# A change to a kernel

A Trainium2 kernel in Tile. Each change is traced through the code before it is run; then its result is given, and at the end why.

## The inputs

From the reference program:

~~~python
D_MODEL = 1024
BATCH = 1
SEQ = 256
DEPTH = 2
CHUNK = 64
MEM_LEN = 256
Q_BLOCK = 128
RMS_EPS = 1e-6
NEG_INF = -1e30
FOX_HEAD_DIM = 64
FOX_HEADS = (D_MODEL // 2) // FOX_HEAD_DIM
DIFF_QK_DIM = 64
DIFF_V_DIM = 2 * DIFF_QK_DIM
DIFF_HEADS = (D_MODEL // 2) // DIFF_V_DIM
ATTN_IN_WIDTH = 3 * FOX_HEADS * FOX_HEAD_DIM + FOX_HEADS + DIFF_HEADS * (4 * DIFF_QK_DIM + DIFF_V_DIM)
MLSTM_HEADS = 4
MLSTM_V_DIM = D_MODEL // MLSTM_HEADS
MLSTM_QK_DIM = MLSTM_V_DIM // 2
MLSTM_CONV = 4
MLSTM_IN_WIDTH = 2 * MLSTM_HEADS * MLSTM_QK_DIM + 2 * MLSTM_HEADS * MLSTM_V_DIM + 2 * MLSTM_HEADS
XATTN_HEADS = 4
XATTN_HEAD_DIM = D_MODEL // XATTN_HEADS
D_FF = 256 * math.ceil(8 * D_MODEL / 3 / 256)
FFN_CONV = 3
N_EVEN = (DEPTH + 1) // 2
N_ODD = DEPTH // 2
GRID_W = 64
CTX_LEN = 256
ROPE_BASE = 10000.0
EPS = 1e-6
MLA_HEADS = 8
MLA_NOPE = 64
MLA_ROPE = 32
MLA_QK = MLA_NOPE + MLA_ROPE
MLA_V = 64
MLA_Q_RANK = 384
MLA_KV_RANK = 256
GQA_HEADS = 8
GQA_KV_HEADS = 2
def setup_inputs(seed=0):
    out = dict(first_inputs(seed))
    for name, value in second_inputs(seed + 1).items():
        if name != "x":
            out[name + "_2"] = value
    return out
def setup_inputs(seed=0):
    import zlib
    import numpy as np
    out = dict(_drawn_inputs(seed))
    spreads = {}
    factors = {'mix_norm': 2.738,
     'xattn_norm': 8.0,
     'mem_norm': 8.0,
     'ffn_norm': 3.289,
     'diff_lk1': 8.0,
     'diff_lq2': 8.0,
     'diff_subln': 5.982,
     'mlstm_b_i': 64.0,
     'mlstm_head_norm': 8.0,
     'ffn_conv_b': 3.367,
     'final_norm': 2.994,
     'ctx_2': 3.317,
     'b_mod_2': 4.074,
     'g_norm1_2': 8.0,
     'g_norm2_2': 6.572,
     'g_cq_2': 8.0,
     'g_ckv_2': 8.0,
     'g_qn_mla_2': 8.0,
     'g_kn_mla_2': 8.0,
     'g_qn_gqa_2': 8.0,
     'g_kn_gqa_2': 8.0,
     'conv_b_2': 8.0}
    for name, (base, spread) in spreads.items():
        noise = np.random.default_rng([zlib.crc32(name.encode()), seed]).standard_normal(out[name].shape)
        drawn = base * np.exp(spread * noise) if base else spread * noise
        out[name] = __import__('jax').numpy.asarray(drawn.astype(out[name].dtype))
    for name, factor in factors.items():
        out[name] = (out[name] * factor).astype(out[name].dtype)
    return out
~~~

## The kernel

This version passes the check below. Parts that the changes do not touch are left out, as marked.

~~~python
import math
from contextlib import ExitStack
from itertools import islice
import concourse.bass as bass
import concourse.tile as tile
from concourse import mybir
F32 = mybir.dt.float32
F32R = mybir.dt.float32r
AF = mybir.ActivationFunctionType
ALU = mybir.AluOpType
AX = mybir.AxisListType
PSUM = bass.MemoryType.PSUM
P = 128
D = 1024
T = 256
FF = 2816
NF = FF // P
NEG = -1e30
EPS = 1e-6
SLOTS, RAWS, SPLITS = 25, 5, 4
ORDER = "NbbbbGQbbKBGVbVVVVOQbOOOQAAAA", "NGQBGKVVQOFOVQVVOAAAOA"
JOB = "at", "at", "mm", "ao"
MERGE = "10F2", "210"
FILL = (1, 0, 0, 0, 0), (4, 0, 0, 1, 0), 0, (5, 0, 0, 0, 0), (5, 1, 0, 1, 0)
BANKS = {"mm": 2, "acc": 2, "at": 2, "tp": 1, "ao": 1}
ROLES = {n: (r.split()[0], k) for r, k in {
    "diag": 3, "junk": 1, "ev": 3, "e y2 u": 4, "pt gg y": 3, "th e1 zq yb fg dr": 3, "sq lg gr mr xs": 2,
    "rb": 1, "qg qm km kg krj ra rb gt mh lamj": 4}.items() for n in r.split()}
class Xt:
    def __init__(self, hi, lo):
        self.hi, self.lo = hi, lo
class Net:
    def __init__(self, ctx, tc, a, out, taps=None):
        self.tc, self.nc, self.a, self.out, self.taps = tc, tc.nc, a, out, taps
        self.ctx = ctx
        self.res = self.pool("res", 1)
        self.sp = self.pool("small", 3)
        self.rawp = self.pool("raw", RAWS)
        self.hlp = self.pool("hl", SPLITS)
        self.ap = self.pool("act", SLOTS)
        self.banks = {t: self.pool(t, n, space=PSUM) for t, n in BANKS.items()}
        self.cp = self.pool("const", 1)
# ... lines 43 to 46 left out
    def pool(self, name, bufs, **k):
        return self.ctx.enter_context(self.tc.tile_pool(name=name, bufs=bufs, **k))
    def use(self, a, b):
        self.alias = {"A": a, "B": b}
    def fill(self, n):
        for _ in range(int(n)):
            next(self.spare, None)
    def tick(self, n=1):
        for _ in range(int(n)):
            next(self.side, None)
    def tap(self, name, t):
        if self.taps is not None and name in self.taps:
            self.nc.sync.dma_start(out=self.taps[name], in_=t)
    def slot(self, shape, dt=F32, name="s", tag="s"):
        return self.ap.tile(shape, dt, name=name, tag=tag, bufs=SLOTS if tag == "s" else 8)
    def work(self, shape, name, dt=F32):
        tag, bufs = ROLES[name]
        return self.wp.tile(shape, dt, name=name, tag=tag, bufs=bufs)
    def small(self, n, name):
        return self.sp.tile([P, n], F32, name=name, tag=f"{name}{n}")
    def bank(self, shape, tag="mm"):
        tag = self.alias.get(tag, tag)
        return self.banks[tag].tile(shape, F32, name=tag, tag=tag)
    def load(self, name, shape, pool=None, src=None, tag=None):
        t = (pool or self.cp).tile(shape, F32, name=name, tag=tag or name)
        self.nc.sync.dma_start(out=t, in_=self.a[name] if src is None else src)
        return t
    def stream(self, name, run=0, short=0):
        return Stream(self, self.a[name], run, short)
    def split(self, src, hi, lo):
        self.nc.scalar.copy(out=hi, in_=src)
        self.nc.vector.tensor_sub(out=lo, in0=src, in1=hi.bitcast(F32))
    def mm3(self, ps, whi, wlo, xhi, xlo, first, last):
        m = self.nc.tensor.matmul
        m(ps, whi, xhi, start=first, stop=False)
        m(ps, whi, xlo, start=False, stop=False)
        m(ps, wlo, xhi, start=False, stop=last)
    def mm3t(self, ps, xhi, xlo, whi, wlo, first, last):
        m = self.nc.tensor.matmul
        m(ps, xhi, whi, start=first, stop=False)
        m(ps, xhi, wlo, start=False, stop=False)
        m(ps, xlo, whi, start=False, stop=last)
    def feat(self, ps, st, ft, x, kt=8):
        hi, lo = st.unit(ft * kt // 8)
        o = (ft * kt % 8) * P
        for k in range(kt):
            w = slice(o + k * P, o + k * P + P)
            self.mm3(ps, hi[:, w], lo[:, w], x[k].hi, x[k].lo, k == 0, k == kt - 1)
    def feats(self, ps, st, ft, xs):
        for i, x in enumerate(xs):
            self.feat(ps[:, i * T:i * T + T], st, ft, x)
    def feat2(self, ps, st, ft, x, along):
        if not along:
            for s in range(2):
                self.feat(ps[:, s], st, ft + s, x)
            return
        us = [st.unit(ft), st.unit(ft + 1)]
        for k in range(8):
            w = slice(k * P, k * P + P)
            for s, (hi, lo) in enumerate(us):
                self.mm3(ps[:, s], hi[:, w], lo[:, w], x[k].hi, x[k].lo, k + s == 0, k + s == 8)
    def feat_pairs(self, st, n, x, emit, base=0):
        for j in range(n // 2):
            ps = self.bank([P, 2, T])
            self.feat2(ps, st, base + 2 * j, x, base + j == 0)
            emit(j, ps)
    def tok(self, st, base, x, nt, emit, width=256, per=4, wide=False, tag="acc", last=False):
        if last:
            us = [st.unit(base + i) for i in range((len(x) + per - 1) // per)]
            for t in range(nt):
                ps, s = self.bank([P, 1, width], tag), slice(t * P, t * P + P)
                for k, v in enumerate(x):
                    hi, lo = us[k // per]
                    w = slice((k % per) * width, (k % per) * width + width)
# ... lines 121 to 124 left out
        ps = [self.bank([P, b, width], tag) for _ in range(nt // b)]
        for k, v in enumerate(x):
            hi, lo = st.unit(base + k // per)
            w = slice((k % per) * width, (k % per) * width + width)
# ... lines 129 to 134 left out
    def new_sums(self, name="ss"):
        ss = self.res.tile([P, 2, 5], F32, name=name, tag=name)
        self.nc.gpsimd.memset(ss[:, :, 4], D * EPS)
        return ss
    def sumsq(self, x, ss, c, ts=(0, 1)):
        for t in ts:
            junk = self.work([P, T], "junk", mybir.dt.bfloat16)
            self.nc.scalar.activation(out=junk, in_=x[:, t, T * c:T * c + T], func=AF.Square, accum_out=ss[:, t, c:c + 1])
    def power(self, out, in_):
        n = in_.shape[-1]
        self.nc.gpsimd.tensor_tensor(out=out, in0=in_, in1=self.mhalf[:, :n], op=ALU.pow)
    def new_xt(self, tag="xt"):
        r = []
        for k in range(8):
            t = self.slot([P, 2, T], F32R, tag, tag)
            if tag == "s":
                self.nc.gpsimd.memset(t[:, 0, :1].bitcast(F32), 0.0)
            r.append(Xt(t[:, 0], t[:, 1]))
        return r
    def joint_xt(self):
        return [Xt(self.slot([P, 512], F32R, "xt", "xt"), self.slot([P, 512], F32R, "xc", "xc")) for _ in range(8)]
    def rstd(self, ss):
        v, r = self.small(2, "nv"), self.small(2, "nr")
        self.nc.vector.tensor_reduce(out=v, in_=ss, axis=AX.X, op=ALU.add)
        self.power(r, v)
        return r
    def begin(self, gain=None):
        self.ss, self.ngain = self.new_sums(), gain
        if gain is not None:
            self.nxt = self.new_xt()
    def chunk(self, c, tag="mm", sums=True):
        nc = self.nc
        if self.ngain is not None:
            ps = self.bank([P, 2, T], tag)
            for i in range(2):
                for t in range(2):
                    nc.tensor.transpose(ps[:, i, t * P:t * P + P], self.x[:, t, T * c + P * i:T * c + P * i + P], self.ident)
            for i in range(2):
                f = 2 * c + i
                self.evac(ps[:, i], self.nxt[f], self.ngain[:, f:f + 1])
        if sums:
            self.sumsq(self.x, self.ss, c)
    def scales(self):
        nc = self.nc
        r = self.rstd(self.ss)
        ps = self.bank([P, T], "tp")
        for t in range(2):
            nc.tensor.matmul(ps[:, t * P:t * P + P], self.one.to_broadcast([P, P]), self.diag(r[:, t:t + 1]), start=True, stop=True)
        rb = self.work([P, T], "rb")
        nc.scalar.copy(out=rb, in_=ps)
        return r, rb.unsqueeze(1).to_broadcast([P, 2, T])
    def rstd1(self, ss, t):
        v, r = self.small(1, "nv"), self.small(1, "nr")
        self.nc.vector.tensor_reduce(out=v, in_=ss[:, t], axis=AX.X, op=ALU.add)
        self.power(r, v)
        return r
    def diag(self, r):
        d = self.work([P, P], "diag")
        self.nc.vector.tensor_scalar(out=d, in0=self.ident, scalar1=r, scalar2=None, op0=ALU.mult)
        return d
    def norm(self, x, ss, gain, shift=None, dst=None):
# ... lines 196 to 208 left out
    def evac(self, ps, d, scale=None, shift=None):
        nc = self.nc
        if shift is not None:
            w = self.work([P, ps.shape[-1]], "ev")
            nc.vector.tensor_scalar(out=w, in0=ps, scalar1=scale, scalar2=shift, op0=ALU.mult, op1=ALU.add)
            nc.scalar.copy(out=d.hi, in_=w)
            nc.vector.tensor_sub(out=d.lo, in0=w, in1=d.hi.bitcast(F32))
        elif scale is not None:
            nc.scalar.activation(out=d.hi, in_=ps, func=AF.Identity, scale=scale)
            nc.vector.scalar_tensor_tensor(out=d.lo, in0=ps, scalar=scale, in1=d.hi.bitcast(F32), op0=ALU.mult, op1=ALU.subtract)
        else:
            nc.scalar.copy(out=d.hi, in_=ps)
            nc.vector.tensor_sub(out=d.lo, in0=ps, in1=d.hi.bitcast(F32))
    def setup(self):
        nc, a = self.nc, self.a
        self.x = self.res.tile([P, 2, D], F32, name="x")
        self.ident = self.load("ident", [P, P], self.res)
# ... lines 226 to 228 left out
        self.mhalf = self.res.tile([P, 16], F32, name="mhalf")
        nc.gpsimd.memset(self.mhalf, -0.5)
        nc.vector.tensor_scalar(out=self.gains, in0=self.gains, scalar1=32.0, scalar2=None, op0=ALU.mult)
        self.one = self.res.tile([P, 1], F32, name="one")
# ... lines 233 to 244 left out
    def masks(self):
        self.tri = self.load("tri", [P, 2, T])
        self.mcausal = self.load("mcausal", [P, 384])
        self.mchunk = self.load("mchunk", [P, 384])
    def sums(self, x, name):
        ss = self.new_sums(name)
        for c in range(4):
            self.sumsq(x, ss, c)
        return ss
    def row(self, i, n):
        return self.ident[:n, i:i + 1].to_broadcast([n, P])
    def add_res(self, c, final=True, job=None):
        def f(s, ps):
            d = self.x[:, s:s + 1, T * c:T * c + T] if job else self.x[:, :, T * c:T * c + T]
            self.nc.vector.tensor_add(out=d, in0=ps, in1=d)
            if job:
                self.sumsq(self.x, self.ss, c, (s,))
                job.part(s)
            elif final:
                self.chunk(c)
        return f
# ... lines 266 to 269 left out
        mx, nb, sm = self.small(n, "mx"), self.small(n, "nb"), self.small(n, "sm")
# ... lines 271 to 280 left out
    def log_sigmoid(self, z, n):
        nc = self.nc
        e, lo = self.small(n, "lse"), self.small(n, "lsl")
        nc.scalar.activation(out=e, in_=z, func=AF.Abs)
        nc.scalar.activation(out=e, in_=e, func=AF.Exp, scale=-1.0)
        nc.scalar.activation(out=e, in_=e, func=AF.Ln, bias=1.0)
        nc.vector.scalar_tensor_tensor(out=lo, in0=z, scalar=0.0, in1=e, op0=ALU.min, op1=ALU.subtract)
        return lo
    def first_tok(self, wname, xt, r, bias):
        v, z = self.slot([P, 2, T], name="v"), self.small(16, "z").rearrange("p (t h) -> p t h", t=2)
        def f(t, ps):
            self.nc.vector.scalar_tensor_tensor(out=z[:, t], in0=ps[:, 0, T:], scalar=r[:, t:t + 1], in1=bias, op0=ALU.mult, op1=ALU.add)
            self.nc.scalar.activation(out=v[:, t], in_=ps[:, 0, :T], func=AF.Identity, scale=r[:, t:t + 1])
        self.tok(self.stream(wname), 0, xt, 2, f, width=264, per=2, wide=True)
        return v, z
    def scaled(self, out, ps, r):
        self.nc.scalar.activation(out=out[:, 0], in_=ps[:, 0], func=AF.Identity, scale=r[:, 0:1])
        self.nc.vector.tensor_scalar(out=out[:, 1], in0=ps[:, 1], scalar1=r[:, 1:2], scalar2=None, op0=ALU.mult)
    def mixer0(self, *fill):
# ... lines 300 to 303 left out
        sf, sv = self.stream("w_qk"), self.stream("w_v")
        def vout(c):
            def f(s, ps):
                v[c] = self.slot([P, 2, T], name="v")
                self.scaled(v[c], ps, r)
            return f
        qk = {}
        def qkout(j, ps):
            qk[j] = self.slot([P, 2, T], name="qk")
            nc.vector.tensor_tensor(out=qk[j], in0=ps, in1=rb, op=ALU.mult)
        def group(g):
            for c in (2 * g, 2 * g + 1)[g == 0:]:
                self.tok(sv, 2 * c - 2, xt, 2, vout(c))
            self.feat_pairs(sf, 8, xt, lambda j, ps: qkout(4 * g + j, ps), base=8 * g)
# ... lines 318 to 323 left out
        fneg = self.cp.tile([8, T], F32, name="fneg", tag="row")
        nc.vector.tensor_scalar(out=fneg, in0=fps, scalar1=-8.0, scalar2=None, op0=ALU.mult)
        frow = self.dram.tile([8, T], F32, name="frow", tag="frow")
        nc.sync.dma_start(out=frow, in_=fneg)
        fm = [self.cp.tile([P, 4, 384], F32, name="fm", tag=f"fm{g}") for g in range(2)]
# ... lines 329 to 343 left out
        nlam = self.cp.tile([P, 1], F32, name="nlam")
# ... lines 345 to 349 left out
        def operand():
            t = self.slot([P, 2, T], F32R)
            o.append(Xt(t[:, 0], t[:, 1]))
            return o[-1]
# ... lines 354 to 411 left out
    def project(self, wname, o, fill, job=None):
        st = self.stream(wname)
        self.fill(fill[0])
        for c in range(4):
            last = job is not None and c == 3
            self.tok(st, 2 * c, o, 2, self.add_res(c, job=job if last else None), last=last)
            self.fill(fill[c + 1])
    def mem_setup(self):
        self.mem = self.res.tile([P, 2, D], F32, name="mem", tag="second")
        for t in range(2):
            self.nc.sync.dma_start(out=self.mem[:, t], in_=self.a["mem"][t])
        self.mss = self.sums(self.mem, "mss")
# ... lines 424 to 428 left out
        def kout(j, ps):
            t = self.slot([P, 2, T], name="mk")
            nc.scalar.copy(out=t, in_=ps)
            k.append(t)
        def vout(t, ps):
            s = self.slot([P, 2, T], name="mv")
            nc.vector.tensor_copy(out=s, in_=ps)
            v.append(s)
# ... lines 437 to 454 left out
        def qout(j, ps):
            q[j] = self.slot([P, 2, T], name="xq")
            nc.scalar.copy(out=q[j], in_=ps)
# ... lines 458 to 485 left out
    def ffn1(self, l, fill):
        nc = self.nc
        xt = self.job.done(self.gains[:, 4 * l + 3])
        cw = self.wp.tile([P, 44, 4], F32, name="cw", tag="cw", bufs=1)
# ... lines 490 to 518 left out
    def mixer1(self, *fill):
# ... lines 520 to 530 left out
        bt = self.cp.tile([P, 2, 4], F32, name="bt")
        ct = self.cp.tile([P, 2, 4], F32, name="ct")
# ... lines 533 to 537 left out
        crow = self.cp.tile([4, T], F32, name="crow", tag="row")
# ... lines 539 to 557 left out
        nm, en = (self.cp.tile([P, 4, 2], F32, name=n) for n in ("nm", "en"))
# ... lines 559 to 573 left out
        v, og = [v0], []
        def vout(t, ps):
            s = self.slot([P, 2, T], name="v")
            self.scaled(s, ps, r)
            v.append(s)
        def gout(t, ps):
            s = self.slot([P, 2, T], name="og")
            for i in range(2):
                nc.scalar.activation(out=s[:, i], in_=ps[:, i], func=AF.Tanh, scale=rh[:, i:i + 1])
            nc.vector.tensor_scalar(out=s, in0=s, scalar1=1.0, scalar2=None, op0=ALU.add)
            og.append(s)
# ... lines 585 to 630 left out
    def modulation(self, l):
        nc = self.nc
        if l == 0:
# ... lines 634 to 638 left out
            self.cs = self.res.tile([P, 8, 32], F32, name="cs")
            nc.gpsimd.memset(self.cs, 0.0)
            nc.vector.tensor_scalar(out=self.cs[:, :, :2], in0=th3, scalar1=0.5, scalar2=None, op0=ALU.mult)
        gates = self.dram.tile([2, 2, 2, 512], F32, name="gates", tag=f"gates{l}")
        cols = {part: self.res.tile([P, 2, 8], F32, name="mc", tag=f"mc{l}{part}") for part in (0, 1, 3, 4)}
        return (cols, gates), self.mod_steps(l, cols, gates)
    def mod_steps(self, l, cols, gates):
        nc = self.nc
        for c3 in range(3):
# ... lines 648 to 650 left out
            for k in range(8):
                for half in range(2):
                    raw = self.rawp.tile([P, 2, 512], F32, name="raw", tag="raw")
# ... lines 654 to 679 left out
    def gate_rows(self, gates, i, streams):
        g = {}
        for s in streams:
            for h in range(2):
                g[s, h] = self.work([P, 512], "gt")
                self.nc.sync.dma_start(out=g[s, h], in_=gates[i, h, s].unsqueeze(0).to_broadcast([P, 512]))
        return g
    def ctx_setup(self):
        self.xc = self.res.tile([P, 2, D], F32, name="xc", tag="second")
        for t in range(2):
            self.nc.sync.dma_start(out=self.xc[:, t], in_=self.a["ctx"][t])
        self.ssc = self.sums(self.xc, "ssc")
        self.rope = self.load("rope", [P, 2, 2, 96], tag="mcausal")
    def rope_table(self, t, g):
        nc = self.nc
        n = g.shape[-1]
        w = n // 2
        r = self.rope[:, :, :, 0:32] if n == 32 else self.rope[:, :, :, 32:96]
        bc = lambda v: v.unsqueeze(1).to_broadcast([P, 2, v.shape[-1]])
        nc.vector.tensor_tensor(out=t[:, 0], in0=r[:, 0], in1=bc(g), op=ALU.mult)
        nc.vector.tensor_tensor(out=t[:, 1, :, :w], in0=r[:, 1, :, :w], in1=bc(g[:, w:]), op=ALU.mult)
        nc.vector.tensor_tensor(out=t[:, 1, :, w:], in0=r[:, 1, :, w:], in1=bc(g[:, :w]), op=ALU.mult)
        return t
    def rotate(self, v, tab):
        nc = self.nc
        _, q, m, n = v.shape
        w = n // 2
        a, b = self.work([P, q, m, n], "ra"), self.work([P, q, m, n], "rb")
        bc = lambda u: u.unsqueeze(2).to_broadcast([P, q, m, u.shape[-1]])
        nc.gpsimd.tensor_tensor(out=a, in0=v, in1=bc(tab[:, 0]), op=ALU.mult)
        nc.vector.tensor_tensor(out=b[:, :, :, :w], in0=v[:, :, :, w:], in1=bc(tab[:, 1, :, :w]), op=ALU.mult)
        nc.vector.tensor_tensor(out=b[:, :, :, w:], in0=v[:, :, :, :w], in1=bc(tab[:, 1, :, w:]), op=ALU.mult)
        nc.vector.tensor_tensor(out=v, in0=a, in1=b, op=ALU.add)
    def take(self, out, ps):
        self.nc.scalar.copy(out=out, in_=ps)
    def head_rstd(self, vs, eps, scale=None, extra=None):
        nc = self.nc
        _, q, m, n = vs[0].shape
# ... lines 718 to 730 left out
    def wide(self, w=512):
        if w == T:
            t = self.slot([P, 2, T], F32R, "hl")
            return Xt(t[:, 0], t[:, 1])
        return Xt(self.slot([P, 512], F32R, "wh"), self.slot([P, 512], F32R, "wl"))
    def part(self, xs, s):
        return [Xt(v.hi[:, s * T:s * T + T], v.lo[:, s * T:s * T + T]) for v in xs]
    def heads_t(self, k, gain, tag="s"):
        nc = self.nc
        tp = self.bank([P, 4, P], "B")
        for h in range(4):
            nc.tensor.transpose(tp[:96, h], k[:, h], self.ident)
        d = self.slot([P, 4, P], name="kq", tag=tag)[:96]
        nc.scalar.activation(out=d, in_=tp[:96], func=AF.Identity, scale=gain)
        return d
    def latent(self, n, base, sf, x, gc, eps, name):
# ... lines 747 to 756 left out
        sm = self.bank([P, 2], "B")
# ... lines 758 to 760 left out
        v, r = self.small(2, "lv"), self.cp.tile([P, 2], F32, name=name, tag=name)
# ... lines 762 to 764 left out
    def layer2_start(self, l, mod):
        nc = self.nc
        L = Layer()
        L.l, (L.cols, L.gates) = l, mod
        gb = self.load("g_rows", [P, 320], src=self.a[f"g_rows{l}"], tag="mchunk")
        L.gc = self.load("g_cols", [P, 9], src=self.a[f"g_cols{l}"])
# ... lines 771 to 774 left out
        L.gr = self.cp.tile([P, 2], F32, name="gr", tag="gr")
        nc.vector.tensor_copy(out=L.gr, in_=gc[:, 0:2])
        nc.gpsimd.memset(L.gr[64:96], 1.0)
        tm = self.cp.tile([P, 2, 2, 2, 32], F32, name="tm", tag="tm")
        tg = self.cp.tile([P, 2, 2, 2, 64], F32, name="tg", tag="tri")
        L.tkm, L.tqm = (self.rope_table(tm[:, i], g[:, 64:]) for i, g in enumerate((gkm, gqm)))
        L.tkg, L.tqg = (self.rope_table(tg[:, i], g) for i, g in enumerate((gkg, gqg)))
        L.kr, L.kx, L.rk, L.rq, L.x = {}, {}, {}, {}, {}
        L.kt, L.v, L.qt, L.ktg, L.vg, L.qtg = {}, {}, {}, {}, {}, {}
        L.om, L.og = {}, {}
        L.qtag = ("s", "xc")[l]
        return L
    def norm1(self, L, s):
        to = L.cols[1][:, s], L.cols[0][:, s], self.new_xt(("xc", "xt")[s])
        L.x[s] = self.jobs[s].done(*to) if s in self.jobs else self.norm(self.xc, self.ssc, *to)
    def kv_grouped(self, L, s):
        nc, gc = self.nc, L.gc
        kv = self.slot([P, 2, 2, P], name="kvg")
        L.ktg[s], L.vg[s] = kv[:, 0], kv[:, 1]
        L.kr[s] = kr = self.cp.tile([P, 2, 1, 32], F32, name="kr", tag=f"kr{s}")
        L.kx[s] = kx = self.cp.tile([P, 2], F32, name="kx", tag=f"kx{s}")
        def f(t, ps):
            nc.vector.tensor_copy(out=L.vg[s][:, t], in_=ps[:, 0, 160:288])
            nc.scalar.copy(out=kr[:, t, 0], in_=ps[:, 0, 0:32])
            j = self.work([P, 32], "krj")
            nc.scalar.activation(out=j, in_=kr[:, t, 0], func=AF.Square, accum_out=kx[:, t:t + 1])
            if s and t:
                self.rotate(kr, L.tkm)
            k = self.work([P, 1, 2, 64], "kg")
            self.take(k, ps[:, :, 32:160].rearrange("p t (m n) -> p t m n", n=64))
            r = self.head_rstd([k], 64 * EPS)
            nc.vector.tensor_tensor(out=k, in0=k, in1=r.unsqueeze(3).to_broadcast([P, 1, 2, 64]), op=ALU.mult)
            if s:
                self.rotate(k, L.tkg[:, :, t:t + 1])
            tp = self.bank([P, P], "B")
            nc.tensor.transpose(tp, k.rearrange("p t m n -> p (t m n)"), self.ident)
            if s:
                nc.scalar.copy(out=L.ktg[s][:, t], in_=tp)
            else:
                nc.scalar.activation(out=L.ktg[s][:, t], in_=tp, func=AF.Identity, scale=gc[:, 2:3])
        self.tok(self.stream(f"w_a{L.l}"), 0, L.x[s], 2, f, width=288, per=2, wide=True, tag="A")
    def q_grouped(self, L, s):
        nc = self.nc
        def gout(c):
            def f(i, ps):
# ... lines 820 to 826 left out
                for t in range(2):
                    for j in range(2):
                        nc.tensor.transpose(tp[:, t, j], q[:, t, 2 * j:2 * j + 2].rearrange("p m n -> p (m n)"), self.ident)
                L.qtg[s, c] = self.slot([P, 2, 2, P], name="qtg", tag=L.qtag)
                if s:
                    nc.scalar.copy(out=L.qtg[s, c], in_=tp)
                else:
                    nc.scalar.activation(out=L.qtg[s, c], in_=tp, func=AF.Identity, scale=L.gc[:, 3:4])
            return f
        sq = self.stream(f"w_q{L.l}")
        for c in range(2):
            self.tok(sq, 2 * c, L.x[s], 2, gout(c), tag="A")
            yield
    def kv_latent(self, L, s):
        nc, gc = self.nc, L.gc
        z, rk = self.latent(2, 0, self.stream(f"w_f{L.l}"), L.x[s], gc[:, 4:6], 256 * EPS, f"rk{s}")
        yield
        kr, kx = L.kr[s], L.kx[s]
        def kout(c):
            def f(_, ps):
# ... lines 847 to 850 left out
                h = self.head_rstd([k[:, :, :, :64] for k in ks], 96 * EPS, rk, kx)
                h2 = self.small(8, "h2").rearrange("p (t m) -> p t m", m=4)
                nc.vector.tensor_tensor(out=h2, in0=h, in1=rk.unsqueeze(2).to_broadcast([P, 2, 4]), op=ALU.mult)
                for t in range(2):
# ... lines 855 to 860 left out
        def vout(c):
            def f(_, ps):
                L.v[s, c] = self.slot([P, 2, T], name="vm")
                for t in range(2):
                    nc.scalar.activation(out=L.v[s, c][:, t], in_=ps[:, t], func=AF.Identity, scale=rk[:, t:t + 1])
            return f
        su = self.stream(f"w_ukv{L.l}")
        for c in range(4):
            self.tok(su, c, z, 2, kout(c) if c < 2 else vout(c - 2), per=2, tag="A")
            yield
    def q_latent(self, L, s):
        nc = self.nc
        z, rq = self.latent(3, 2, self.stream(f"w_f{L.l}"), L.x[s], L.gc[:, 6:9], 384 * EPS, f"rq{s}")
        yield
        def qout(half):
            def f(t, ps):
                rs = rq[:, t:t + 1]
                q = self.work([P, 1, 4, 96], "qm")
                self.take(q, ps.rearrange("p t (m n) -> p t m n", n=96))
                h = self.head_rstd([q], 96 * EPS, rs)
                h2 = self.small(4, "h2")
                nc.vector.tensor_scalar(out=h2, in0=h[:, 0], scalar1=rs, scalar2=None, op0=ALU.mult)
                nc.vector.tensor_tensor(out=q[:, 0], in0=q[:, 0], in1=h2.unsqueeze(2).to_broadcast([P, 4, 96]), op=ALU.mult)
                if s:
                    self.rotate(q[:, :, :, 64:], L.tqm[:, :, t:t + 1])
                L.qt[s, t, half] = self.heads_t(q[:, 0], (L.gr if s else L.gc)[:96, 1:2], L.qtag)
            return f
        su = self.stream(f"w_uq{L.l}")
        for half in range(2):
            self.tok(su, 3 * half, z, 2, qout(half), width=384, per=1, wide=True, tag="A")
            yield
    def attend_latent(self, L, s):
        return self.attend(s, L.om,
                           lambda j, i, t: L.qt[s, t, (2 * j + i) // 4][:, (2 * j + i) % 4],
                           lambda j, i, u: L.kt[u // 2, u % 2, (2 * j + i) // 4][:, (2 * j + i) % 4],
                           lambda j, i, u: L.v[u // 2, j // 2][:, u % 2, 64 * (2 * (j % 2) + i):64 * (2 * (j % 2) + i) + 64])
    def attend_grouped(self, L, s):
        return self.attend(s, L.og,
                           lambda j, i, t: L.qtg[s, j // 2][64 * i:64 * i + 64, t, j % 2],
                           lambda j, i, u: L.ktg[u // 2][64 * i:64 * i + 64, u % 2],
                           lambda j, i, u: L.vg[u // 2][:, u % 2, 64 * i:64 * i + 64])
    def layer2(self, L, last):
        def beside(n):
            self.use("at", "tp")
            self.tick(n)
            self.use("mm", "acc")
        gs = {"K": self.kv_grouped, "G": self.q_grouped, "V": self.kv_latent, "Q": self.q_latent, "O": self.attend_grouped, "A": self.attend_latent}
        gs = {n: g(L, 1) for n, g in gs.items() if n != "K"}
        four = None
        ss = (1,) if last else (0, 1)
        xs = lambda: [L.x[s] for s in ss]
        merge = self.merge(L.l, ss)
        for o in ORDER[last]:
            if o == "N":
                self.norm1(L, 1)
            elif o == "K":
                self.kv_grouped(L, 1)
            elif o == "F":
                four = self.fourier(self.stream(f"w_f{L.l}"), xs(), ss)
            elif o in "bB":
                beside(1 if o == "b" else 99)
            else:
                next(gs[o], None)
        for o in MERGE[last]:
            if o == "F":
                four = self.fourier(self.stream(f"w_f{L.l}"), xs(), ss)
            else:
                merge(int(o), (L.om, L.og, four)[int(o)], xs())
        self.mix_out(L, merge.ys, ss)
        return self.ffn2(L, ss, last)
    def attend(self, s, out, qf, kf, vf):
        nc = self.nc
        nk = 4 if s else 2
        for j in range(4):
            ops = self.bank([P, 2, P], "ao")
            for t in range(2):
                pts = []
                pss = [self.bank([P, nk, P], "at") for i in range(2)]
                for u in range(nk):
                    for i in range(2):
                        nc.tensor.matmul(pss[i][:, u], qf(j, i, t), kf(j, i, u), start=True, stop=True)
                for i, ps in enumerate(pss):
                    nb, sm = self.small(1, "nb"), self.small(1, "sm")
                    nc.vector.tensor_reduce(out=nb, in_=ps, axis=AX.XY, op=ALU.max, negate=True)
                    e = self.work([P, nk, P], "e")
                    nc.scalar.activation(out=e, in_=ps, func=AF.Exp, bias=nb, accum_out=sm)
                    rs = self.small(1, "rs")
                    nc.vector.reciprocal(out=rs, in_=sm)
                    nc.vector.tensor_scalar(out=e, in0=e, scalar1=rs, scalar2=None, op0=ALU.mult)
                    tp = self.bank([P, nk, P], "tp")
                    for u in range(nk):
                        nc.tensor.transpose(tp[:, u], e[:, u], self.ident)
                    pt = self.work([P, nk, P], "pt")
                    nc.scalar.copy(out=pt, in_=tp)
                    pts.append(pt)
                for u in range(nk):
                    for i in range(2):
                        nc.tensor.matmul(ops[64 * i:64 * i + 64, t], vf(j, i, u), pts[i][:, u], start=(u == 0), stop=(u == nk - 1))
            if j % 2 == 0:
                o = self.slot([P, 2, T], name="oa")
            out[s, j] = o[:, j % 2]
            nc.scalar.copy(out=out[s, j], in_=ops.rearrange("p t q -> p (t q)"))
            yield
    def fourier(self, sf, xs, ss):
        nc = self.nc
        W = len(xs) * T
        cc = self.wide(T)
        raw = self.work([P, T], "dr")
        nc.sync.dma_start(out=raw, in_=self.a["dft_c"])
        self.split(raw, cc.hi, cc.lo)
        cl = []
        for t in range(2):
            raw = self.work([P, 512], "dr")
            nc.sync.dma_start(out=raw, in_=self.a["dft_l"][t])
            c = self.wide()
            self.split(raw, c.hi, c.lo)
            cl.append(c)
        out = {}
        for g in range(4):
            ps = self.bank([P, W])
            self.feats(ps, sf, 5 + g, xs)
            x = self.wide(W)
            self.evac(ps, x)
            op = self.bank([P, W], "ao")
            for s in range(len(xs)):
                ps = self.bank([P, 2, T], "acc")
                for t in range(2):
                    c = slice((2 * s + t) * P, (2 * s + t) * P + P)
                    self.mm3t(ps[:, t], x.hi[:, c], x.lo[:, c], cc.hi, cc.lo, True, True)
                u = self.wide()
                self.evac(ps.rearrange("p t c -> p (t c)"), u)
                n = 0
                for t in range(2):
                    for k in range(2):
                        w = slice(t * T + k * P, t * T + k * P + P)
                        r = slice(k * T, k * T + T)
                        self.mm3(op[:, s * T:s * T + T], u.hi[:, w], u.lo[:, w], cl[t].hi[:, r], cl[t].lo[:, r], n == 0, n == 3)
                        n += 1
            if len(xs) > 1 or g % 2 == 0:
                of = self.slot([P, 512], name="of")
            o = of[:, (W * g) % 512:(W * g) % 512 + W]
            nc.scalar.copy(out=o, in_=op)
            for n, s in enumerate(ss):
                out[s, g] = o[:, n * T:n * T + T]
        return out
    def merge(self, l, ss):
        nc = self.nc
        W = 2 * len(ss) * P
        st = self.stream(f"w_gb{l}")
        def f(i, branch, xs):
            o = []
            for j in range(4):
                o.append(self.wide(W))
                for n, s in enumerate(ss):
                    w = slice(n * T, n * T + T)
                    self.split(branch[s, j], o[j].hi[:, w], o[j].lo[:, w])
            first = not f.ys
            for n in range(8):
                ps = self.bank([P, W])
                self.feats(ps, st, 12 * i + 3 * (n // 2) + n % 2, xs)
                th = self.work([P, W], "th")
                nc.scalar.activation(out=th, in_=ps, func=AF.Tanh, scale=0.5)
                ps = self.bank([P, W], "acc")
                self.feat(ps, st, 2 * (12 * i + 3 * (n // 2) + 2) + n % 2, o, kt=4)
                if first and (len(ss) > 1 or n % 2 == 0):
                    y = self.slot([P, 512], name="y")
                    f.ys += [y] if len(ss) > 1 else [y[:, :T], y[:, T:]]
                d = f.ys[n] if first else self.work([P, W], "yb")
                nc.vector.scalar_tensor_tensor(out=d, in0=th, scalar=1.0, in1=ps, op0=ALU.add, op1=ALU.mult)
                if not first:
                    nc.vector.tensor_add(out=f.ys[n], in0=f.ys[n], in1=d)
        f.ys = []
        return f
    def mix_out(self, L, ys, ss):
        nc = self.nc
        W = 2 * len(ss) * P
        yx = []
        for y in ys:
            d = self.wide(W)
            nc.scalar.activation(out=d.hi, in_=y, func=AF.Identity, scale=0.5)
            nc.vector.scalar_tensor_tensor(out=d.lo, in0=y, scalar=0.5, in1=d.hi.bitcast(F32), op0=ALU.mult, op1=ALU.subtract)
            yx.append(d)
        gt = self.gate_rows(L.gates, 0, ss)
        self.begin2(ss)
        so = self.stream(f"w_o{L.l}")
        cols = L.cols
        self.xt2 = self.new_xt() if len(ss) == 1 else self.joint_xt()
        def done(s):
            self.jobs[s].done(cols[4][:, s], cols[3][:, s], self.xt2 if len(ss) == 1 else self.part(self.xt2, s))
        for c in range(4):
            self.tok(so, 2 * c, yx, len(ss) * 2, self.gated(gt, c, ss, last=c == 3, done=done), last=c == 3)
    def begin2(self, ss):
        self.begin()
        if 0 in ss:
            self.ssc = self.new_sums("ssc")
        self.jobs = {s: Norm(self, (getattr(self, "xc", None), self.x)[s], (getattr(self, "ssc", None), self.ss)[s]) for s in ss}
    def gated(self, gt, c, ss, sums=True, final=False, last=False, done=None):
        nc = self.nc
        def f(i, ps):
            s, ts = (ss[i // 2], (i % 2,)) if last else (ss[i], (0, 1))
            x, sm = ((self.xc, getattr(self, "ssc", None)), (self.x, self.ss))[s]
            n = len(ts)
            w = self.work([P, n, T], "gr")
# ... lines 1064 to 1067 left out
            if final:
                nc.sync.dma_start(out=self.out[0, ts[0] * P:(ts[0] + n) * P, c * T:c * T + T].rearrange("(t p) c -> p t c", p=P), in_=d)
            elif sums:
                self.sumsq(x, sm, c, ts)
                if last:
                    self.jobs[s].part(ts[0])
# ... lines 1074 to 1076 left out
    def ffn2(self, L, ss, last):
        nc, l, cols = self.nc, L.l, L.cols
        ns, W = len(ss), len(ss) * T
        xt = self.xt2
        cw = self.wp.tile([P, 22, 2, 4], F32, name="cw", tag="cw", bufs=1)
        nc.sync.dma_start(out=cw, in_=self.a[f"conv2_{l}"])
        nc.vector.tensor_scalar(out=cw[:, :, 1], in0=cw[:, :, 1], scalar1=0.5, scalar2=None, op0=ALU.mult)
        gt = self.gate_rows(L.gates, 1, ss)
        self.begin2(ss)
        if not last:
            mod, self.side = self.modulation(l + 1)
        up, down = self.stream(f"w_up2_{l}"), self.stream(f"w_dn2_{l}", 3, 768)
        for js in (range(0, 11), range(11, 22)):
            hs = []
            for j in js:
                self.tick(2)
                ys = []
                for s in range(2):
                    ps = self.bank([P, ns, T], ("mm", "acc")[s])
                    self.feat(ps.rearrange("p s t -> p (s t)"), up, 2 * j + s, xt)
                    w = cw[:, j, s]
                    y = self.work([P, ns, T], "y2")
                    nc.scalar.activation(out=y, in_=ps, func=AF.Identity, scale=w[:, 1:2], bias=w[:, 3:4])
                    nc.vector.scalar_tensor_tensor(out=y[:, :, 1:], in0=ps[:, :, :T - 1], scalar=w[:, 0:1], in1=y[:, :, 1:], op0=ALU.mult, op1=ALU.add)
                    nc.vector.scalar_tensor_tensor(out=y[:, :, :T - 1], in0=ps[:, :, 1:], scalar=w[:, 2:3], in1=y[:, :, :T - 1], op0=ALU.mult, op1=ALU.add)
                    ys.append(y.rearrange("p s t -> p (s t)"))
                th = self.work([P, W], "th")
                nc.scalar.activation(out=th, in_=ys[0], func=AF.Tanh, scale=0.5)
                nc.vector.scalar_tensor_tensor(out=th, in0=th, scalar=1.0, in1=ys[0], op0=ALU.add, op1=ALU.mult)
                nc.vector.tensor_mul(out=th, in0=th, in1=ys[1])
                hs.append(self.wide(W))
                self.split(th, hs[-1].hi, hs[-1].lo)
            base = js[0] // 11 * 3
            if base == 0 or last:
                for c in range(4):
                    self.tick()
                    end = last and base > 0
                    self.tok(down, 6 * c + base, hs, 2 * ns, self.gated(gt, c, ss, base > 0, end, end and c == 3), last=end and c == 3)
                continue
            for s in ss:
                for c in range(4):
                    self.tick(s == 0 or c == 0)
                    self.tok(self.stream(f"w_dn2_{l}", 3, 768), 6 * c + base, self.part(hs, s), 2, self.gated(gt, c, (s,), last=c == 3), last=c == 3)
                if s == 0:
                    nxt = self.layer2_start(l + 1, mod)
                    self.side = self.context(nxt, False)
                    self.use("at", "tp")
        self.use("mm", "acc")
        return None if last else nxt
    def context(self, L, queries):
        self.norm1(L, 0)
        yield
        self.kv_grouped(L, 0)
        yield
        if queries:
            yield from self.q_grouped(L, 0)
        yield from self.kv_latent(L, 0)
        if queries:
            yield from self.q_latent(L, 0)
            yield from self.attend_grouped(L, 0)
            yield from self.attend_latent(L, 0)
    def pt3(self, e):
        tp = self.bank([P, 384], "tp")
        for n in range(3):
            self.nc.tensor.transpose(tp[:, n * P:n * P + P], e[:, [0, 128, 256][n]:[0, 128, 256][n] + P], self.ident)
        pt = self.work([P, 384], "pt")
        self.nc.scalar.copy(out=pt, in_=tp)
        return pt
class Layer:
    pass
class Norm:
    def __init__(self, net, x, ss):
        self.net, self.x, self.ss = net, x, ss
    def part(self, t):
        net = self.net
        r = net.rstd1(self.ss, t)
        if not t:
            self.ps = [net.bank([P, 2, T], n) for n in JOB]
        d = net.diag(r)
        for f in range(8):
            net.nc.tensor.matmul(self.ps[f // 2][:, f % 2, t * P:t * P + P], self.x[:, t, f * P:f * P + P], d, start=True, stop=True)
    def done(self, gain, shift=None, dst=None):
        dst = dst or self.net.new_xt()
        for f in range(8):
            self.net.evac(self.ps[f // 2][:, f % 2], dst[f], gain[:, f:f + 1], None if shift is None else shift[:, f:f + 1])
        return dst
class Final(Norm):
    def __init__(self, net):
        super().__init__(net, net.x, net.new_sums("ssf"))
        self.g = []
        for h in range(2):
            g = net.work([P, 512], "fg")
            net.nc.sync.dma_start(out=g, in_=net.a["fin_row"][:, 512 * h:512 * h + 512])
            net.nc.vector.tensor_scalar(out=g, in0=g, scalar1=32.0, scalar2=None, op0=ALU.mult)
            self.g.append(g)
    def part(self, t):
        net = self.net
        r = net.rstd1(net.ss, t)
        for h in range(2):
            d = self.x[:, t, 512 * h:512 * h + 512]
            net.nc.vector.scalar_tensor_tensor(out=d, in0=d, scalar=r, in1=self.g[h], op0=ALU.mult, op1=ALU.mult)
            for c in (2 * h, 2 * h + 1):
                net.sumsq(self.x, self.ss, c, (t,))
        super().part(t)
class Stream:
    def __init__(self, net, ap, run=0, short=0):
        self.net, self.ap, self.done, self.raw = net, ap, {}, {}
        self.n, self.w = ap.shape[0], ap.shape[2]
        self.run, self.short = run, short
    def width(self, i):
        return self.short if self.run and i % self.run == self.run - 1 else self.w
    def unit(self, i):
        if i not in self.done:
            net, w = self.net, self.width(i)
            raw = net.rawp.tile([P, 1024], F32, name="raw", tag="raw")
            net.nc.sync.dma_start(out=raw[:, :w], in_=self.ap[i, :, :w])
            hi = net.hlp.tile([P, 1024], F32R, name="hi", tag="hi")
            lo = net.hlp.tile([P, 1024], F32R, name="lo", tag="lo")
            net.split(raw[:, :w], hi[:, :w], lo[:, :w])
            self.done = {i: (hi, lo)}
        return self.done[i]
def lay(i):
# ... lines 1199 to 1202 left out
    def fmode(w):
        k, n = w.shape
        return c(w.reshape(k // P, P, n // P, P).transpose(2, 1, 0, 3).reshape(-1, P, k))
    def tmode(w, width=256, per=4):
        k, n = w.shape
        kt = k // P
        return c(w.reshape(kt // per, per, P, n // width, width).transpose(3, 0, 2, 1, 4).reshape(-1, P, per * width))
    def down(w):
        z = np.zeros((P, w.shape[1]), w.dtype)
        return tmode(np.concatenate([w[:11 * P], z, w[11 * P:], z]))
    def cols(v):
        return v.reshape(-1, P).T
    def pairs(w):
        k, n = w.shape
        return fmode(w.reshape(k, 2, NF, P).transpose(0, 2, 1, 3).reshape(k, n))
    def convs(w, b):
        return c(np.concatenate([w, b[None]]).reshape(4, 2, NF, P).transpose(3, 2, 1, 0).reshape(P, 2 * NF, 4))
# ... lines 1220 to 1254 left out
    for l in range(2):
# ... lines 1256 to 1276 left out
        r[f"g_cols{l}"] = c(np.concatenate([np.stack([pad(gk), pad(gq), np.tile(gkg, 2), np.tile(gqg, 2)], 1),
# ... lines 1278 to 1297 left out
def body(tc, a, out, taps=None, upto=99):
    with ExitStack() as ctx:
# ... lines 1300 to 1303 left out
        def spare():
            net.mem_setup()
            yield from net.mem_kv(0)
            yield from net.mem_kv(1)
            net.ctx_setup()
            part["L"] = net.layer2_start(0, mod)
            yield from net.context(part["L"], True)
# ... lines 1311 to 1330 left out
        L = net.layer2(part["L"], False)
# ... lines 1332 to 1335 left out
def kernel(**inputs):
# ... lines 1337 to 1340 left out
    for name, a in lay(inputs).items():
        arrays[f"in_{name}_dram"] = a
        aps[name] = nc.dram_tensor(f"in_{name}_dram", a.shape, mybir.dt.from_np(a.dtype), kind="ExternalInput").ap()
    out = nc.dram_tensor("out_0_dram", (1, T, D), F32, kind="ExternalOutput").ap()
# ... lines 1345 to 1349 left out
~~~

## The check

Each version is built for the chip and then run in the instruction-level simulator with its race detector on. The run must end, and the outputs must be finite and agree with the reference within bounds. A version can fail by a data race, a semaphore race, a deadlock, NaN or inf, wrong values, a read of memory that it has not written, or a refusal by the build. The simulator fills memory that was never written with NaN and refuses most reads of bytes that still belong to an earlier tile. Tile gives a tile its slot at its first write; tiles of one tag take their slots in the order in which the code first writes them, while other ready work may be reordered; a deadlock over slots is found when the kernel is built.

## Change 1, to the kernel above

~~~diff
--- before.py
+++ after.py
@@ -17,8 +17,8 @@
 NF = FF // P
 NEG = -1e30
 EPS = 1e-6
-SLOTS, RAWS, SPLITS = 25, 5, 4
-ORDER = "NbbbbGQbbKBGVbVVVVOQbOOOQAAAA", "NGQBGKVVQOFOVQVVOAAAOA"
+SLOTS, RAWS, SPLITS = 29, 5, 4
+ORDER = "NbbbbGbbbbQbbbbKBG" + 5 * "VO" + "OOOOOQAAQ" + 8 * "A", "NGQBGK" + 4 * "OF" + 5 * "OV" + "OQAQA" + 8 * "2A"
 JOB = "at", "at", "mm", "ao"
 MERGE = "10F2", "210"
 FILL = (1, 0, 0, 0, 0), (4, 0, 0, 1, 0), 0, (5, 0, 0, 0, 0), (5, 1, 0, 1, 0)
@@ -906,62 +906,77 @@
             self.use("mm", "acc")
         gs = {"K": self.kv_grouped, "G": self.q_grouped, "V": self.kv_latent, "Q": self.q_latent, "O": self.attend_grouped, "A": self.attend_latent}
         gs = {n: g(L, 1) for n, g in gs.items() if n != "K"}
-        four = None
+        four = {}
         ss = (1,) if last else (0, 1)
-        xs = lambda: [L.x[s] for s in ss]
         merge = self.merge(L.l, ss)
+        def beyond(o):
+            if o not in gs:
+                xs = [L.x[s] for s in ss]
+                gs[o] = self.fourier(self.stream(f"w_f{L.l}"), xs, ss, four) if o == "F" else merge(int(o), (L.om, L.og, four)[int(o)], xs)
+            return gs[o]
         for o in ORDER[last]:
             if o == "N":
                 self.norm1(L, 1)
             elif o == "K":
                 self.kv_grouped(L, 1)
-            elif o == "F":
-                four = self.fourier(self.stream(f"w_f{L.l}"), xs(), ss)
             elif o in "bB":
                 beside(1 if o == "b" else 99)
             else:
-                next(gs[o], None)
+                next(beyond(o), None)
         for o in MERGE[last]:
-            if o == "F":
-                four = self.fourier(self.stream(f"w_f{L.l}"), xs(), ss)
-            else:
-                merge(int(o), (L.om, L.og, four)[int(o)], xs())
+            for _ in beyond(o):
+                pass
         self.mix_out(L, merge.ys, ss)
         return self.ffn2(L, ss, last)
     def attend(self, s, out, qf, kf, vf):
         nc = self.nc
         nk = 4 if s else 2
-        for j in range(4):
-            ops = self.bank([P, 2, P], "ao")
-            for t in range(2):
-                pts = []
-                pss = [self.bank([P, nk, P], "at") for i in range(2)]
-                for u in range(nk):
-                    for i in range(2):
-                        nc.tensor.matmul(pss[i][:, u], qf(j, i, t), kf(j, i, u), start=True, stop=True)
-                for i, ps in enumerate(pss):
-                    nb, sm = self.small(1, "nb"), self.small(1, "sm")
-                    nc.vector.tensor_reduce(out=nb, in_=ps, axis=AX.XY, op=ALU.max, negate=True)
-                    e = self.work([P, nk, P], "e")
-                    nc.scalar.activation(out=e, in_=ps, func=AF.Exp, bias=nb, accum_out=sm)
-                    rs = self.small(1, "rs")
-                    nc.vector.reciprocal(out=rs, in_=sm)
-                    nc.vector.tensor_scalar(out=e, in0=e, scalar1=rs, scalar2=None, op0=ALU.mult)
-                    tp = self.bank([P, nk, P], "tp")
-                    for u in range(nk):
-                        nc.tensor.transpose(tp[:, u], e[:, u], self.ident)
-                    pt = self.work([P, nk, P], "pt")
-                    nc.scalar.copy(out=pt, in_=tp)
-                    pts.append(pt)
-                for u in range(nk):
-                    for i in range(2):
-                        nc.tensor.matmul(ops[64 * i:64 * i + 64, t], vf(j, i, u), pts[i][:, u], start=(u == 0), stop=(u == nk - 1))
-            if j % 2 == 0:
-                o = self.slot([P, 2, T], name="oa")
-            out[s, j] = o[:, j % 2]
-            nc.scalar.copy(out=out[s, j], in_=ops.rearrange("p t q -> p (t q)"))
+        es, pts, o, ops = {}, {}, {}, {}
+        def logits(j, t):
+            pss = [self.bank([P, nk, P], "at") for i in range(2)]
+            for u in range(nk):
+                for i in range(2):
+                    nc.tensor.matmul(pss[i][:, u], qf(j, i, t), kf(j, i, u), start=True, stop=True)
+            r = []
+            for ps in pss:
+                nb, sm = self.small(1, "nb"), self.small(1, "sm")
+                nc.vector.tensor_reduce(out=nb, in_=ps, axis=AX.XY, op=ALU.max, negate=True)
+                r.append(self.work([P, nk, P], "e"))
+                nc.scalar.activation(out=r[-1], in_=ps, func=AF.Exp, bias=nb, accum_out=sm)
+                rs = self.small(1, "rs")
+                nc.vector.reciprocal(out=rs, in_=sm)
+                nc.vector.tensor_scalar(out=r[-1], in0=r[-1], scalar1=rs, scalar2=None, op0=ALU.mult)
+            return r
+        def turned(e):
+            tp = self.bank([P, nk, P], "tp")
+            for u in range(nk):
+                nc.tensor.transpose(tp[:, u], e[:, u], self.ident)
+            pt = self.work([P, nk, P], "pt")
+            nc.scalar.copy(out=pt, in_=tp)
+            return pt
+        def values(j, t):
+            if not t:
+                ops[j] = self.bank([P, 2, P], "ao")
+            for u in range(nk):
+                for i in range(2):
+                    nc.tensor.matmul(ops[j][64 * i:64 * i + 64, t], vf(j, i, u), pts[j, t][i][:, u], start=(u == 0), stop=(u == nk - 1))
+            if t:
+                if j % 2 == 0:
+                    o[0] = self.slot([P, 2, T], name="oa")
+                out[s, j] = o[0][:, j % 2]
+                nc.scalar.copy(out=out[s, j], in_=ops[j].rearrange("p t q -> p (t q)"))
+        units = [(j, t) for j in range(4) for t in range(2)]
+        for n in range(10):
+            if n < 8:
+                es[n] = logits(*units[n])
+            if 0 < n < 9:
+                pts[units[n - 1]] = [turned(es[n - 1][0])]
+            if n > 1:
+                values(*units[n - 2])
+            if 0 < n < 9:
+                pts[units[n - 1]].append(turned(es[n - 1][1]))
             yield
-    def fourier(self, sf, xs, ss):
+    def fourier(self, sf, xs, ss, out):
         nc = self.nc
         W = len(xs) * T
         cc = self.wide(T)
@@ -975,13 +990,12 @@
             c = self.wide()
             self.split(raw, c.hi, c.lo)
             cl.append(c)
-        out = {}
         for g in range(4):
             ps = self.bank([P, W])
             self.feats(ps, sf, 5 + g, xs)
             x = self.wide(W)
             self.evac(ps, x)
-            op = self.bank([P, W], "ao")
+            op = self.bank([P, W])
             for s in range(len(xs)):
                 ps = self.bank([P, 2, T], "acc")
                 for t in range(2):
@@ -1002,7 +1016,7 @@
             nc.scalar.copy(out=o, in_=op)
             for n, s in enumerate(ss):
                 out[s, g] = o[:, n * T:n * T + T]
-        return out
+            yield
     def merge(self, l, ss):
         nc = self.nc
         W = 2 * len(ss) * P
@@ -1029,6 +1043,7 @@
                 nc.vector.scalar_tensor_tensor(out=d, in0=th, scalar=1.0, in1=ps, op0=ALU.add, op1=ALU.mult)
                 if not first:
                     nc.vector.tensor_add(out=f.ys[n], in0=f.ys[n], in1=d)
+                yield
         f.ys = []
         return f
     def mix_out(self, L, ys, ss):
~~~

### Trace

1. The hunks in order.
 - `SLOTS` 25 to 29: tag "s" gains four [P,2,T] F32 buffers. `ORDER`: new sequences.
 - `layer2`: `four` becomes a dict filled in place; `beyond` makes F and the merge digits generators in `gs`.
 - `attend`: ten steps instead of four; `es`, `pts`, `ops`, `o` persist over yields. Tags at, tp, ao, "e" (4), "pt" (3), smalls nb/sm/rs.
 - `fourier`: takes `out`, yields per `g`; `op` moves from "ao" to the default "mm".
 - `merge`: `f` yields after each of eight `n`.

2. Do the generator counts finish what readers need? `attend` yields 10 times. `ORDER[0]`: O appears 5 in `5 * "VO"`, then 5 in "OOOOO": 10. A: 2 + 8 = 10. Q: one in the prefix, two around "AA": 3, which is z plus two halves. V: 5 (z plus four). G: 2. `ORDER[1]`: G 2; Q 1+2; O 4+5+1 = 10; F 4; V 5; A 2+8 = 10; "2" eight times. Every generator has emitted all its instructions when its last letter is met, and `MERGE` drains any remainder.

3. Is an operand read before its dictionary entry exists? O's first call needs `L.qtg[1, 0]`, `L.ktg[0]`, `L.ktg[1]`. G, K and the exhausting B all precede the first O in both strings. A reads `L.qt[s, t, (2 * j + i) // 4]`: units (0,0), (0,1) at the first two A calls are half 0, made by the Q before them. Half 1 is first read at j = 2, call 5, after the last Q. `L.kt` and `L.v` for s = 1 come from V, complete before A. All keys are present.

4. Does `merge` see `four` and `f.ys` properly? `beyond("2")` evaluates `(L.om, L.og, four)[2]` to the dict, already holding g = 0..3 after the four F calls in `ORDER[1]`, or after the drained F in "10F2". `first = not f.ys` runs at the generator's first next and is kept as a local, so for "2" it stays True over all eight steps. Generators "1" and "0" start after that and find `f.ys` non-empty. In `MERGE[1]` the digit 2 resumes the old generator, which simply ends. `merge.ys` is then eight entries: with one stream, four tiles give two views each.

5. Trace `attend` by hand. n = 0: `logits(0,0)` writes two "e". n = 1: `logits(0,1)` writes two more, 4 of 4; then turn e[0][0] (pt 1), turn e[0][1] (pt 2). n = 2: two "e" of unit 0 are already read, so two slots are free; turn e[1][0] takes pt 3; `values(0,0)` reads unit 0's two pts; turn e[1][1] reuses one. n = 5 has the same shape: "e" 4, pt 3. n = 8: no logits, turned(7), `values(3,0)`. n = 9: `values(3,1)`. Could the third pt stall? Unit n-2's pair plus one is three, and `values`, which releases the pair, is written before the fourth. That fits exactly.

6. PSUM inside it: two "at" banks are read only by the reduce and the Exp of the same `logits`, so the next pair follows. "tp" has one buffer, drained by `nc.scalar.copy(out=pt, in_=tp)` before the next turn. `ops[j]` is first written at t = 0, stays open through one yield, and is drained at t = 1. In `ops`, i = 0 and i = 1 use different partition halves, hence different quadrants; by the Trainium skill's PSUM page `first_mm` clears only the quadrants written. The t = 1 start clears bits of a t = 0 group that is already complete, and data stays. Tile's semaphores order the copy against bank writes.

7. Could anything else claim "ao" while `ops[j]` is open over a yield? That could be a deadlock. Old `fourier` used "ao" and is now interleaved with O; its `op` moved to "mm". Per `g`: `ps` on one mm bank, drained by `evac`, then `op` on the other, then "acc" for the inner `ps`. [P,512] F32 is 2 KiB, one bank. `op` is copied out before the yield. V, Q, G run with A = "mm", B = "acc"; merge uses "mm" and "acc". None is at, tp or ao.

8. What of the side generator, whose s = 0 attends now yield inside an open "ao"? In `layer2` the b steps interleave with N, G, Q and K, on "mm"/"acc"; B exhausts it before main O. N's JOB banks (at, at, mm, ao) are written before layer2 and read at N, ahead of the b steps. Were an s = 0 attend already open when JOB's "ao" is first written, it could hang. That depends on fills in `body` and `mem_kv`, left out; context has 12 yields before attending. No printed line shows the overlap.

9. Is any "e" or "pt" user beside a suspended attend starved? A suspension holds two of each, leaving two "e" and one pt. Visible neighbours use "qg"-tag, "th"-tag and "dr" work. `kout`, `head_rstd` and `latent` are partly left out.

10. "s" slots, layer 0, by printed allocations. Before main O: kvg, 4 kt, 2 vm, 4 oa of s = 0, 11 in all. After VO: plus kvg, 2 qtg, 4 kt, 2 vm, 2 oa: 22. O's end frees 2 qtg and 2 kvg (18); Q adds 4, A's oa 2: at most 24. The latent z (at most five more if it lay in "s") would give at most 27 at VO and at most 27 later: under 29. Layer 1 keeps qt in "xc": without the tiles of `wide`, 8 kt + 4 vm + 2 + 2 oa + 2 of + 4 y = 22 at most.

11. Tag "s" in `ORDER[1]` also takes the "hl" tiles of `wide` ("hl" is only their name): `cc` 1, `x` one at a time, merge's o 4 after Q ended, and, if z lies there, Q's z 3 and later V's z 2. "wh"/"wl", names in tag "s" too: cl 2 and u, two tiles each. Streams: each yield falls on a unit boundary (fourier 5+g, merge's units reloaded per n), so no split unit is held over a yield.

12. Space: four slots of 2 KiB add 8 KiB per partition. The total cannot be formed, as `setup` and `__init__` are partly left out.

13. Weighing: no failure follows from a printed line. The riskiest new access is the suspended `ops[j]` in the single "ao" bank beside `fourier`, closed by `op = self.bank([P, W])`. Residual risks are the 8 KiB and the side attend against JOB's "ao". A pass is forecast.

Verdict before the run: it passes the check (chance of passing: 77 in 100).

### Result

The version passed the check. It also gave the right result on a Trainium2 chip.

## Why change 1 passed

A near version deadlocked:

~~~text
DeadlockException: Deadlock detected!
Tile ss_24619 (needed by I-24620, InstMemset from kernel.py::137) is waiting for a slot of tag 'ss' (without tag= or offset=, a tile's tag is its name) of pool 'res' (bufs=1); all of that tag's slots are held by ss_24262.
Tile ao_21727 (needed by I-21739, InstMatmult from kernel.py::81) is waiting for a slot of tag 'ao' (without tag= or offset=, a tile's tag is its name) of pool 'ao' (bufs=1); all of that tag's slots are held by ao_21677.
[cut]
~~~

From that version to this one:

~~~diff
--- before.py
+++ after.py
@@ -996,5 +996,5 @@
             x = self.wide(W)
             self.evac(ps, x)
-            op = self.bank([P, W], "ao")
+            op = self.bank([P, W])
             for s in range(len(xs)):
                 ps = self.bank([P, 2, T], "acc")
~~~

The easiest place to break is the single "ao" buffer. `values` now takes `ops[j] = self.bank([P, 2, P], "ao")` at t = 0 and drains it only at t = 1, one `yield` later. In the second layer `4 * "OF"` puts a `fourier` step inside that gap. The third O call (n = 2) opens `ops[0]`, then F runs g = 2, then the fourth O call finishes `ops[0]`. `op = self.bank([P, W])` keeps F on "mm", whose two buffers hold `ps` and `op`, while the inner `ps` uses "acc".

The near version differs only in `op = self.bank([P, W], "ao")`. Its `op` would need the slot that `ops[0]` holds, while the copy that releases `ops[0]` first writes an `oa` of tag "s", which comes in code order after the `of` of g = 2, and that `of` is copied from `op`. The message shows this shape: `ao_21727`, needed by the InstMatmult I-21739, waits for `ao_21677`, in a pool with bufs=1. The pair is `op` and `ops[0]`: line 81 is the first matmul of `mm3`, through which `op` is written, and `ops[0]` is the only "ao" tile open at that point. The wait of `ss_24619` on `ss_24262` is likely downstream. The rule, that one slot must be released before the next tile of its tag is written, comes from the message. The first layer runs F from `MERGE`, after both attends have ended.

The trace in hindsight. The forecast was right; step 7 decided it by asking who else claims "ao" during a yield and naming the moved `op`.

Step 9, "A suspension holds two of each", is false at the ends: after n = 0 it holds two "e" and no pt, after n = 8 two pt and no "e". Step 10, "After VO: plus kvg, 2 qtg, 4 kt, 2 vm, 2 oa: 22", is false: five O calls reach n = 4, so only j = 0 has made an "oa", giving at most 21 (and 26, not 27, with the latent z). The second comes at n = 7; the later 24 stands as an upper bound. Step 4's "for "2" it stays True" holds in the last layer only: in the first layer "10F2" drains digit 1 first, so `first` is True for "1" and False for "2".

Steps 8 to 12 touched left-out lines. The pass settles the doubts over JOB's "ao" in step 8 and the 8 KiB in step 12.

To carry over. When a generator is changed to yield while it holds a tile of a one-buffer PSUM tag, list every step the order string can run in that gap and check that none first writes a tile of the same tag.
